# FFN input projection on the tensor engine: contraction split into two 64-row halves on paired PSUM banks, with a new completion semaphore

A Trainium2 kernel in raw Bass, reviewed for correctness before it was run.

## The reference

~~~python
import jax, jax.numpy as jnp
from jax import lax
import numpy as np
D_MODEL = 1024
BATCH = 1
SEQ = 512
DEPTH = 2
N_A_LAYERS = DEPTH // 2
N_B_LAYERS = DEPTH - N_A_LAYERS
D_FF = 2816
RMS_EPS = 1e-6
RWKV_HEAD_DIM = 64
RWKV_HEADS = D_MODEL // RWKV_HEAD_DIM
D_DECAY_LORA = 64
D_AAA_LORA = 64
D_MV_LORA = 32
D_GATE_LORA = 64
GN_EPS = 64e-5
DIL_GROUPS = ((128, 1), (512, 4), (2048, 16))
N_GROUPS = len(DIL_GROUPS)
ATTN_HEAD_DIM = 64
ATTN_HEADS = D_MODEL // ATTN_HEAD_DIM
Q_WIDTH = N_GROUPS * ATTN_HEADS * ATTN_HEAD_DIM
NEG_INF = -1e30
kernel_name = "rwkv7_yoco_dilated_macaron"
def rms_norm(x, g):
    xf = x.astype(jnp.float32)
    y = xf * lax.rsqrt(jnp.mean(xf * xf, axis=-1, keepdims=True) + RMS_EPS)
    return (y * g.astype(jnp.float32)).astype(x.dtype)
def swiglu(h, w_in, w_out):
    gate, up = jnp.split(h @ w_in, 2, axis=-1)
    return (jax.nn.silu(gate) * up) @ w_out
def token_shift(x):
    return jnp.pad(x, ((0, 0), (1, 0), (0, 0)))[:, :-1]
def rwkv7_recurrence(r, decay, k, v, a, b):
    Bsz, T, H, N = r.shape
    def step(S, inp):
        r_t, w_t, k_t, v_t, a_t, b_t = inp
        sa = jnp.einsum('bhij,bhj->bhi', S, a_t)
        S = S * w_t[:, :, None, :] + sa[..., None] * b_t[:, :, None, :] + v_t[..., None] * k_t[:, :, None, :]
        y = jnp.einsum('bhij,bhj->bhi', S, r_t)
        return S, y
    xs = tuple(jnp.moveaxis(t.astype(jnp.float32), 1, 0) for t in (r, decay, k, v, a, b))
    S0 = jnp.zeros((Bsz, H, N, N), jnp.float32)
    _, ys = lax.scan(step, S0, xs)
    return jnp.moveaxis(ys, 0, 1)
def rwkv7_time_mix(h, v_first, vres, mu, w_rkv, w0, w1, w2, a0, a1, a2, g1, g2,
                   k_k, k_a, r_k, ln_w, ln_b, w_o):
    Bsz, T, C = h.shape
    heads = lambda t: t.reshape(Bsz, T, RWKV_HEADS, RWKV_HEAD_DIM)
    xx = token_shift(h) - h
    xr, xw, xk, xv, xa, xg = [h + xx * mu[j] for j in range(6)]
    r = xr @ w_rkv[0]
    k = xk @ w_rkv[1]
    v = xv @ w_rkv[2]
    w = -jax.nn.softplus(-(w0 + jnp.tanh(xw @ w1) @ w2)) - 0.5
    decay = jnp.exp(-jnp.exp(w.astype(jnp.float32)))
    if vres is None:
        v_first = v
    else:
        v0, v1, v2 = vres
        v = v + (v_first - v) * jax.nn.sigmoid(v0 + (xv @ v1) @ v2)
    a = jax.nn.sigmoid(a0 + (xa @ a1) @ a2)
    g = jax.nn.sigmoid(xg @ g1) @ g2
    kk = heads(k * k_k).astype(jnp.float32)
    kk = kk / jnp.maximum(jnp.linalg.norm(kk, axis=-1, keepdims=True), 1e-12)
    k = k * (1.0 + (a - 1.0) * k_a)
    rh, kh, vh = heads(r), heads(k), heads(v)
    y = rwkv7_recurrence(rh, heads(decay), kh, vh, -kk, kk * heads(a))
    mean = jnp.mean(y, axis=-1, keepdims=True)
    var = jnp.mean(jnp.square(y - mean), axis=-1, keepdims=True)
    y = ((y - mean) * lax.rsqrt(var + GN_EPS)).reshape(Bsz, T, C) * ln_w + ln_b
    bonus = jnp.sum(rh * kh * r_k, axis=-1, keepdims=True) * vh
    y = y.astype(h.dtype) + bonus.reshape(Bsz, T, C)
    return (y * g) @ w_o, v_first
def dilated_group_attention(q, k, v, window, dilation):
    Bsz, T, H, Dh = q.shape
    blk = window // dilation
    Tp = -(-T // window) * window
    M = Tp // dilation
    NB = M // blk
    def to_blocks(t):
        t = jnp.pad(t, ((0, 0), (0, Tp - T), (0, 0), (0, 0)))
        t = t.reshape(Bsz, M, dilation, H, Dh).transpose(0, 2, 1, 3, 4)
        return t.reshape(Bsz, dilation, NB, blk, H, Dh)
    def with_prev(t):
        prev = jnp.pad(t, ((0, 0), (0, 0), (1, 0), (0, 0), (0, 0), (0, 0)))[:, :, :-1]
        return jnp.concatenate([prev, t], axis=3)
    def from_blocks(t):
        t = t.reshape((Bsz, dilation, M) + t.shape[4:])
        t = jnp.swapaxes(t, 1, 2).reshape((Bsz, Tp) + t.shape[3:])
        return t[:, :T]
    qb, kb, vb = to_blocks(q), to_blocks(k), to_blocks(v)
    ks, vs = with_prev(kb), with_prev(vb)
    s = jnp.einsum('brnqhd,brnkhd->brnhqk', qb, ks).astype(jnp.float32)
    qi = jnp.arange(blk)[:, None]
    kj = jnp.arange(2 * blk)[None, :]
    band = (kj >= qi) & (kj <= qi + blk)
    mask = band[None] & ((jnp.arange(NB)[:, None, None] > 0) | (kj >= blk)[None])
    s = jnp.where(mask[None, None, :, None], s, NEG_INF)
    m = jnp.max(s, axis=-1, keepdims=True)
    p = jnp.exp(s - m)
    l = jnp.sum(p, axis=-1, keepdims=True)
    o = jnp.einsum('brnhqk,brnkhd->brnqhd', p / l, vs.astype(jnp.float32))
    lse = jnp.swapaxes((m + jnp.log(l))[..., 0], -1, -2)
    return from_blocks(o), from_blocks(lse)
def shared_kv(x, kv_norm, w_kv, k_gain):
    Bsz, T, _ = x.shape
    kv = (rms_norm(x, kv_norm) @ w_kv).reshape(Bsz, T, 2, N_GROUPS, ATTN_HEADS, ATTN_HEAD_DIM)
    k = rms_norm(kv[:, :, 0], k_gain[:, None, :])
    return k, kv[:, :, 1]
def dilated_attention_mixer(h, k_sh, v_sh, w_q, q_gain, w_o):
    Bsz, T, _ = h.shape
    q = (h @ w_q).reshape(Bsz, T, N_GROUPS, ATTN_HEADS, ATTN_HEAD_DIM)
    q = rms_norm(q, q_gain[:, None, :]) * ATTN_HEAD_DIM ** -0.5
    outs, lses = [], []
    for g, (win, dil) in enumerate(DIL_GROUPS):
        o, lse = dilated_group_attention(q[:, :, g], k_sh[:, :, g], v_sh[:, :, g], win, dil)
        outs.append(o)
        lses.append(lse)
    alpha = jax.nn.softmax(jnp.stack(lses, axis=0), axis=0)
    o = jnp.sum(alpha[..., None] * jnp.stack(outs, axis=0), axis=0)
    return o.reshape(Bsz, T, ATTN_HEADS * ATTN_HEAD_DIM).astype(h.dtype) @ w_o
def setup_inputs(seed: int = 0) -> dict:
    key = jax.random.key(seed)
    ks = iter(jax.random.split(key, 40))
    f32 = jnp.float32
    D, F, NA, NB = D_MODEL, D_FF, N_A_LAYERS, N_B_LAYERS
    H, N = RWKV_HEADS, RWKV_HEAD_DIM
    def nrm(shape, scale):
        return jax.random.normal(next(ks), shape, f32) * scale
    def gain(shape):
        return 1.0 + nrm(shape, 0.02)
    def unif(shape, lo, hi):
        return jax.random.uniform(next(ks), shape, f32, lo, hi)
    return {
        "x": nrm((BATCH, SEQ, D), 1.0),
        "ffn_norm": gain((DEPTH, 2, D)),
        "ffn_w_in": nrm((DEPTH, 2, D, 2 * F), D ** -0.5),
        "ffn_w_out": nrm((DEPTH, 2, F, D), F ** -0.5),
        "mix_norm": gain((DEPTH, D)),
        "rwkv_mu": unif((NA, 6, D), 0.0, 1.0),
        "rwkv_w_rkv": nrm((NA, 3, D, D), D ** -0.5),
        "rwkv_w0": unif((NA, D), -5.0, -1.0),
        "rwkv_w1": nrm((NA, D, D_DECAY_LORA), D ** -0.5),
        "rwkv_w2": nrm((NA, D_DECAY_LORA, D), 0.1 * D_DECAY_LORA ** -0.5),
        "rwkv_a0": nrm((NA, D), 0.1),
        "rwkv_a1": nrm((NA, D, D_AAA_LORA), D ** -0.5),
        "rwkv_a2": nrm((NA, D_AAA_LORA, D), 0.5 * D_AAA_LORA ** -0.5),
        "rwkv_v0": 1.0 + nrm((NA - 1, D), 0.1),
        "rwkv_v1": nrm((NA - 1, D, D_MV_LORA), D ** -0.5),
        "rwkv_v2": nrm((NA - 1, D_MV_LORA, D), 0.5 * D_MV_LORA ** -0.5),
        "rwkv_g1": nrm((NA, D, D_GATE_LORA), D ** -0.5),
        "rwkv_g2": nrm((NA, D_GATE_LORA, D), D_GATE_LORA ** -0.5),
        "rwkv_k_k": 0.85 + nrm((NA, D), 0.05),
        "rwkv_k_a": 1.0 + nrm((NA, D), 0.05),
        "rwkv_r_k": nrm((NA, H, N), 0.1),
        "rwkv_ln_w": gain((NA, D)),
        "rwkv_ln_b": nrm((NA, D), 0.02),
        "rwkv_w_o": nrm((NA, D, D), D ** -0.5),
        "kv_norm": gain((D,)),
        "w_kv": nrm((D, 2 * Q_WIDTH), D ** -0.5),
        "k_norm": gain((N_GROUPS, ATTN_HEAD_DIM)),
        "attn_w_q": nrm((NB, D, Q_WIDTH), D ** -0.5),
        "q_norm": gain((NB, N_GROUPS, ATTN_HEAD_DIM)),
        "attn_w_o": nrm((NB, ATTN_HEADS * ATTN_HEAD_DIM, D), (ATTN_HEADS * ATTN_HEAD_DIM) ** -0.5),
    }
def reference(x, ffn_norm, ffn_w_in, ffn_w_out, mix_norm, rwkv_mu, rwkv_w_rkv, rwkv_w0,
              rwkv_w1, rwkv_w2, rwkv_a0, rwkv_a1, rwkv_a2, rwkv_v0, rwkv_v1, rwkv_v2,
              rwkv_g1, rwkv_g2, rwkv_k_k, rwkv_k_a, rwkv_r_k, rwkv_ln_w, rwkv_ln_b, rwkv_w_o,
              kv_norm, w_kv, k_norm, attn_w_q, q_norm, attn_w_o):
    v_first = None
    k_sh = None
    v_sh = None
    for l in range(DEPTH):
        x = x + 0.5 * swiglu(rms_norm(x, ffn_norm[l, 0]), ffn_w_in[l, 0], ffn_w_out[l, 0])
        h = rms_norm(x, mix_norm[l])
        if l < N_A_LAYERS:
            vres = None if l == 0 else (rwkv_v0[l - 1], rwkv_v1[l - 1], rwkv_v2[l - 1])
            y, v_first = rwkv7_time_mix(h, v_first, vres, rwkv_mu[l], rwkv_w_rkv[l], rwkv_w0[l],
                                        rwkv_w1[l], rwkv_w2[l], rwkv_a0[l], rwkv_a1[l], rwkv_a2[l],
                                        rwkv_g1[l], rwkv_g2[l], rwkv_k_k[l], rwkv_k_a[l], rwkv_r_k[l],
                                        rwkv_ln_w[l], rwkv_ln_b[l], rwkv_w_o[l])
        else:
            i = l - N_A_LAYERS
            y = dilated_attention_mixer(h, k_sh, v_sh, attn_w_q[i], q_norm[i], attn_w_o[i])
        x = x + y
        x = x + 0.5 * swiglu(rms_norm(x, ffn_norm[l, 1]), ffn_w_in[l, 1], ffn_w_out[l, 1])
        if l == N_A_LAYERS - 1:
            k_sh, v_sh = shared_kv(x, kv_norm, w_kv, k_norm)
    return x
_drawn_inputs = setup_inputs
def setup_inputs(seed=0):
    import zlib
    import numpy as np
    out = dict(_drawn_inputs(seed))
    spreads = {}
    factors = {'ffn_norm': 3.323,
     'mix_norm': 2.884,
     'rwkv_w1': 8.0,
     'rwkv_w2': 8.0,
     'rwkv_k_k': 3.06,
     'rwkv_ln_w': 5.329,
     'rwkv_ln_b': 5.223,
     'kv_norm': 8.0,
     'k_norm': 8.0,
     'q_norm': 8.0}
    for name, (base, spread) in spreads.items():
        noise = np.random.default_rng([zlib.crc32(name.encode()), seed]).standard_normal(out[name].shape)
        drawn = base * np.exp(spread * noise) if base else spread * noise
        out[name] = __import__('jax').numpy.asarray(drawn.astype(out[name].dtype))
    for name, factor in factors.items():
        out[name] = (out[name] * factor).astype(out[name].dtype)
    return out
~~~

## The kernel before

This version passed the check below.

Parts that the change does not touch are left out, as marked.

~~~python
from contextlib import ExitStack
import numpy as np
import concourse.bass as bass
from concourse import mybir
F32 = mybir.dt.float32
F32R = mybir.dt.float32r
ALU = mybir.AluOpType
ACT = mybir.ActivationFunctionType
AX = mybir.AxisListType
BF16 = mybir.dt.bfloat16
NEG = -1e30
P = 128
SLOTS = 4
LEAD = SLOTS - 1
CHUNK = 1024
KV_PHASE = 3
LEVELS = 6
ORDER = """
    ktok-1.0 btok-1.0 ynorm-2.0 tu+0.0 s-1.0 flip+0.0 gs+0.3 inv-1.0 state-1.3 kp+2.0 z-1.1 kka+1.0
    zs-2.1 decay-2.1 xs+0.3 bkb+2.0 lift+0.1 tw+0.0 zwza+1.0 ta+0.0 uscan+1.0 join+0.1 dec+0.0 zs-2.2
    decay-2.2 state-1.4 gs+0.4 uscan+1.1 s-1.1 kkp+1.0 lift+0.2 z-1.2 inv-1.1 flip+0.1 bkk+2.0 state-1.5
    bsp+0.0 s-1.2 join+0.2 root-3.0 xs+0.4 z-1.3 lift+0.3 bv+0.0 flip+0.2 arr+1.0 s-1.3 state-1.6
# ... lines 23 to 29 left out
EARLY = ("zwza", "tw", "ta", "dec", "undec", "pscan", "uscan", "pend", "tk", "kkp", "kk", "kka", "kp", "ara", "arr",
         "bkb", "bkk", "rk")
SPLIT_AT = ("tw", "dec", "ta", "undec")
WO_TAIL = [(k, m) for k in range(2) for m in (3, 4, 2, 6, 7)] + [(0, 5), (1, 5)] + [(2, m) for m in (3, 4, 2, 6, 7, 5)]
# ... lines 34 to 56 left out
def build(nc, a, out, lo=0, upto=99):
    x_in = a["x"]
    _, T, D = x_in.shape
    KT = D // P
    FF = a["ffn_w_out"].shape[2]
    FT = FF // P
    TB = T // P
    EPS = 1e-6
    GROUPS = FT // 2
    G_CHUNKS = KT // 2
    FFN_CHUNKS = GROUPS * G_CHUNKS + FT
    assert T == 512 and D == 1024 and FT % 2 == 0 and GROUPS % 2 == 1 and (FT - 2) % SLOTS == 0
    ctx = ExitStack()
    with ctx:
        def sb(name, shape, dt=F32):
            return ctx.enter_context(nc.sbuf_tensor(name, shape, dt))
        def sem(name):
            return ctx.enter_context(nc.semaphore(name))
        GN_EPS = 64e-5
        psum = ctx.enter_context(nc.psum_tensor("bank", [P, 8, 512], F32))
        bank = [psum[:, i, :] for i in range(8)]
        def tensors(stack, **shapes):
            return [stack.enter_context(nc.sbuf_tensor(n, [P, *sh], dt)) for n, (sh, dt) in shapes.items()]
        CH, HD = 64, 64
        NC, UNITS = T // CH, 2 * TB
        K_SQ_AT = 3 * KT * P + 32 + KT * (T + 1) + 12 * T
# ... lines 83 to 122 left out
        NG = a["k_norm"].shape[0]
        HEADS = D // HD
# ... lines 125 to 145 left out
        k_dram = nc.dram_tensor("k_dram", (NG, KT, P, T), F32, kind="Internal").ap()
        v_dram = nc.dram_tensor("v_dram", (NG, TB, P, D), F32, kind="Internal").ap()
        PAR = {}
# ... lines 149 to 165 left out
        ROWS_A = P // KT
        def col(name, k):
            return par[:, PAR[name] + k:PAR[name] + k + 1]
        PAR_QK = len(vectors) * KT
        PAR_LOADS = [(PAR["ffn00"], 4, a["ffn_norm"].rearrange("l s d -> (l s d)")),
# ... lines 171 to 173 left out
        PAR_EXT = PAR_QK + 2 * NG
# ... lines 175 to 182 left out
        mix_ready = sem("mix_ready")
        mix_hi_ready = sem("mix_hi_ready")
        mix_lo_ready = sem("mix_lo_ready")
        projected = sem("projected")
        projection_copied = sem("projection_copied")
        mask_step = sem("mask_step")
        masks_ready = sem("masks_ready")
        work_done = sem("work_done")
        work_read = dict(act=sem("work_read_act"), dve=sem("work_read_dve"))
        EVENTS = dict(
            exps=2, scan=4, kk=1, tk=1, kka=1, kp=1, ar=2, bk=2, pend=1, rk=1, bs=1,
            x_odd=1, lift=6, gs=6, join=5, xs=5,
            zv=2, yv=1, kv=1, z=NC - 1, zs=NC, read_out=NC - 1, st=NC - 1, decayed=NC - 2,
            state=NC - 1, y=NC, yt=1, gn=6, tail=2, ysq=1, root=1, bv=1, y_hi=1, y_lo=1)
        S = {name: sem(f"rwkv_{name}") for name in EVENTS}
        squared, norm_summed, norm_root, norm_inv = [sem(n) for n in ("squared", "norm_summed", "norm_root", "norm_inv")]
        v_even_copied, v_odd_copied, sel_ready, resets_ready = [sem(n) for n in (
            "v_even_copied", "v_odd_copied", "sel_ready", "resets_ready")]
        par_landed = sem("par_landed")
        x_landed = [sem(f"x_landed{b}") for b in range(TB)]
        par_turned = sem("par_turned")
        par_ready = sem("par_ready")
        x_turned = sem("x_turned")
        id_zero = sem("id_zero")
        const_ready = sem("const_ready")
        w_landed = [[sem(f"w_landed{i}_{h}") for h in range(2)] for i in range(SLOTS)]
        w_hi_ready = sem("w_hi_ready")
        w_lo_ready = sem("w_lo_ready")
        w_used = sem("w_used")
        x_new = sem("x_new")
        sq_ready = sem("sq_ready")
        ssq_ready = sem("ssq_ready")
        xg_hi_ready = sem("xg_hi_ready")
        xg_lo_ready = sem("xg_lo_ready")
        ms_ready = sem("ms_ready")
        var_ready = sem("var_ready")
        inv_ready = sem("inv_ready")
        root_ready = sem("root_ready")
        diag_ready = sem("diag_ready")
        spread_done = sem("spread_done")
        rstd_ready = sem("rstd_ready")
        rstd_step = sem("rstd_step")
        squares_spread = sem("squares_spread")
        gate_scaled = sem("gate_scaled")
        up_scaled = sem("up_scaled")
        silu_done = sem("silu_done")
        hid_done = sem("hid_done")
        hid_hi_ready = sem("hid_hi_ready")
        hid_lo_ready = sem("hid_lo_ready")
        out_done = sem("out_done")
        y_turned = sem("y_turned")
        y_ready = sem("y_ready")
        y_right_ready = sem("y_right_ready")
        y_stored = sem("y_stored")
        stored = [sem(f"stored{i}") for i in range(2)]
        keys_landed = [[sem(f"keys_landed{i}_{g}") for g in range(3)] for i in range(2)]
        values_landed = [[sem(f"values_landed{i}_{g}") for g in range(3)] for i in range(2)]
        (staged_even, staged_odd, v_even, v_odd, group_normed, group_turned, group_squared, group_summed,
         group_inv, group_var, group_root, gains_ready, attn_mask_step, attn_const, negmax_ready,
         scores_done, p_ready, pv_done, converted, merged, exps_ready, weights_ready,
         w_spread, weighted, o_hi_ready, o_lo_ready, spread_source, picked_done) = [sem(n) for n in (
             "staged_even", "staged_odd", "v_even", "v_odd", "group_normed", "group_turned",
             "group_squared", "group_summed", "group_inv", "group_var", "group_root", "gains_ready", "attn_mask_step",
             "attn_const", "negmax_ready", "scores_done", "p_ready", "pv_done", "converted", "merged",
             "exps_ready", "weights_ready", "w_spread", "weighted", "o_hi_ready", "o_lo_ready", "spread_source", "picked_done")]
        u_copied = [sem(f"u_copied{f}") for f in range(2)]
        turn_done = [sem(f"turn_done{i}") for i in range(2)]
        turn_read = [sem(f"turn_read{i}") for i in range(2)]
        def plus(const, i, step):
            return const if i is None else i * step + const
        def load_chunk(sp, c, halves, i=None, step=0):
            s = c % SLOTS
            if i is not None or c >= SLOTS:
                sp.wait_ge(w_lo_ready, plus(c - SLOTS + 1, i, step))
            for h, (src, place) in enumerate(halves):
                sp.dma_start(place(w_raw[:, s, :]), src).then_inc(w_landed[s][h], 16)
        def row_halves(src):
            return [(src[:, h * 512:(h + 1) * 512], lambda slot, h=h: slot[:, h * 512:(h + 1) * 512])
                    for h in range(2)]
        def column_halves(srcs):
            return [(src, lambda slot, h=h: slot.rearrange("p (kt n) -> p kt n", kt=2)[:, :, h * 256:(h + 1) * 256])
                    for h, src in enumerate(srcs)]
        def split_hi(act, c, i=None, step=0):
            s = c % SLOTS
            for h in range(2):
                act.wait_ge(w_landed[s][h], plus((c // SLOTS + 1) * 16, i, step * 16 // SLOTS))
            if i is not None or c >= SLOTS:
                act.wait_ge(w_used, plus(c - SLOTS + 1, i, step))
            act.activation(w_hi[:, s, :], w_raw[:, s, :], ACT.Copy).then_inc(w_hi_ready, 1)
        def split_lo(pool, c, i=None, step=0):
            s = c % SLOTS
            pool.wait_ge(w_hi_ready, plus(c + 1, i, step))
            pool.tensor_tensor(w_lo[:, s, :], w_raw[:, s, :], w_hi[:, s, :].bitcast(F32),
                               ALU.subtract).then_inc(w_lo_ready, 1)
# ... lines 277 to 284 left out
        def split_lo_run(pool, c, n):
# ... lines 286 to 290 left out
            for u in range(n):
                split_lo(pool, c + u)
        def products(pe, o, s, w0, x_hi, x_lo, start, stop):
            hi, lo = w_hi[:, s, w0:w0 + P], w_lo[:, s, w0:w0 + P]
            pe.matmul(o, hi, x_hi, start=start, stop=False)
            pe.matmul(o, hi, x_lo, start=False, stop=False)
            return pe.matmul(o, lo, x_hi, start=False, stop=stop)
        def products_turned(pe, o, s, w0, x_hi, x_lo, start, stop):
            hi, lo = w_hi[:, s, w0:w0 + 512], w_lo[:, s, w0:w0 + 512]
            pe.matmul(o, x_hi, hi, start=start, stop=False)
            pe.matmul(o, x_lo, hi, start=False, stop=False)
            return pe.matmul(o, x_hi, lo, start=False, stop=stop)
        def place(ph, m):
            return ph["order"].index(m)
        def update_dve(dve, ph):
            u, p, st = ph["update"], ph["prep"], ph["stat"]
            def new_x(i):
                m = ph["order"][i]
                if u == 0:
                    dve.wait_ge(x_turned, i + 1)
                    dve.tensor_copy(x[:, m], bank[m][:, :]).then_inc(x_new, 1)
                    return
                if i == KT - 1:
                    dve.wait_ge(w_used, ph["c0"])
                elif ph["order"] == IN_ORDER:
                    dve.wait_ge(out_done, ph["outs"] + i + 1)
                elif i == 3:
                    dve.wait_ge(w_used, ph["c0"] - G_CHUNKS)
                else:
                    dve.wait_ge(out_done, ph["outs"] + i + 1 - i // 4)
                dve.scalar_tensor_tensor(x[:, m], bank[m][:, :], ph["scale"], x[:, m],
                                         ALU.mult, ALU.add).then_inc(x_new, 1)
            def low(i):
                m = ph["order"][i]
# ... lines 325 to 348 left out
            for i in range(first, KT):
# ... lines 350 to 353 left out
                if ph["ssq"] is not None:
                    add_squares(i)
        def update_act(act, ph, first=0, end=KT):
            u, p, st = ph["x"], ph["prep"], ph["stat"]
            for i in range(first, end):
                m = ph["order"][i]
                act.wait_ge(x_new, KT * u + i + 1)
                if ph["update"] is None:
                    act.wait_ge(w_used, ph["c0"] - QKV_CHUNKS + m // 2 + 1)
                if p is not None:
                    act.activation(xg_hi[:, m], x[:, m], ACT.Copy, scale=col(ph["gain"], m)).then_inc(xg_hi_ready, 1)
                if st is not None:
                    if KT * ph["ssq"] + i >= 2:
# ... lines 367 to 372 left out
        def mean_square_pe(pe, ph, b):
            if b == 0:
                pe.wait_ge(ssq_ready, KT * (ph["ssq"] + 1))
                pe.wait_ge(x_new, KT * (ph["x"] + 1))
            ts = slice(b * P, (b + 1) * P) if b < TB else slice(b - TB, T, TB)
            last = pe.matmul(bank[7][:, b:b + 1], ssq[:, ts], ones[:, 0:1], start=True, stop=True)
            if b == columns(ph) - 1:
                last.then_inc(ms_ready, 1)
        def spread_squares_pe(pe, ph):
            pe.wait_ge(ssq_ready, KT * (ph["ssq"] + 1))
            pe.wait_ge(x_new, KT * (ph["x"] + 1))
            if ph["cols"] is not None:
                pe.wait_ge(var_ready, ph["cols"] + 1)
            pe.matmul(bank[7][:, :], ones[:, :], ssq[:, :], start=True, stop=True).then_inc(squares_spread, 1)
        def rstd_dve(dve, ph):
            n = ph["rstd"]
            dve.wait_ge(squares_spread, n + 1)
            if ph["copied"]:
                dve.wait_ge(lora_scaled, 3)
            dve.tensor_scalar(rstd[:, :], bank[7][:, :], 1.0 / D, EPS, ALU.mult, ALU.add).then_inc(rstd_step, 1)
            dve.wait_ge(rstd_step, 2 * n + 1)
            dve.reciprocal(rstd[:, :], rstd[:, :]).then_inc(rstd_step, 1)
        def rstd_act(act, ph):
            act.wait_ge(rstd_step, 2 * (ph["rstd"] + 1))
            act.activation(rstd[:, :], rstd[:, :], ACT.Sqrt).then_inc(rstd_ready, 1)
        def spread_pe(pe, ph):
            pe.wait_ge(diag_ready, TB)
# ... lines 400 to 420 left out
        PAIRS = GROUPS // 2
        IN_ORDER = tuple(range(KT))
        STEP = 2 * G_CHUNKS
        def peeled(ph):
            return int(ph["nth"] == 0)
        def ffn_load(sp, ph):
            n, c0 = ph["n"], ph["c0"]
            w_in = a["ffn_w_in"][n // 2, n % 2].rearrange("(kt p) (h n) -> p kt h n", p=P, h=2)
            w_out = a["ffn_w_out"][n // 2, n % 2]
            def group(c, g, i=None, js=range(G_CHUNKS)):
                for j in js:
                    load_chunk(sp, c + j, column_halves([
# ... lines 433 to 449 left out
        def ffn_act(act, ph):
            n, c0 = ph["n"], ph["c0"]
            base = ph["nth"] * FT
            def silus(t, i=None):
                for f in range(2):
                    act.wait_ge(gate_scaled, plus(base + t + f + 1, i, 4))
                    act.activation(gate[:, f], gate[:, f], ACT.Silu).then_inc(silu_done, 1)
                for f in range(2):
                    act.wait_ge(hid_done, plus(base + t + f + 1, i, 4))
                    act.activation(hid_hi[:, bass.ds(plus(t + f, i, 4), 1), :], up[:, f:f + 1, :],
                                   ACT.Copy).then_inc(hid_hi_ready, 1)
# ... lines 461 to 477 left out
        def ffn_dve(dve, ph):
            n, c0 = ph["n"], ph["c0"]
            base = ph["nth"] * FT
            def evacuate(t, half, i=None):
                dve.wait_ge(w_used, plus(c0 + G_CHUNKS * (t // 2 + 1), i, STEP))
                for f in range(2):
                    dve.tensor_tensor(gate[:, f], bank[4 * half + f][:, :], rstd[:, :],
                                      ALU.mult).then_inc(gate_scaled, 1)
                for f in range(2):
                    if i is not None or base + t > 0:
                        dve.wait_ge(hid_lo_ready, plus(base + t, i, 4))
                    dve.tensor_tensor(up[:, f], bank[4 * half + 2 + f][:, :], rstd[:, :],
                                      ALU.mult).then_inc(up_scaled, 1)
                for f in range(2):
                    dve.wait_ge(silu_done, plus(base + t + f + 1, i, 4))
                    dve.wait_ge(up_scaled, plus(base + t + f + 1, i, 4))
                    dve.tensor_tensor(up[:, f], gate[:, f], up[:, f], ALU.mult).then_inc(hid_done, 1)
                for f in range(2):
                    dve.wait_ge(hid_hi_ready, plus(base + t + f + 1, i, 4))
                    tile = bass.ds(plus(t + f, i, 4), 1)
                    dve.tensor_tensor(hid_lo[:, tile, :], up[:, f:f + 1, :], hid_hi[:, tile, :].bitcast(F32),
                                      ALU.subtract).then_inc(hid_lo_ready, 1)
            dve.wait_ge(rstd_ready, ph["rstd"] + ph["copied"] + 1)
            if peeled(ph):
                for u in range(2):
                    evacuate(2 * u, u)
            with dve.Fori(peeled(ph), PAIRS) as i:
                for u in range(2):
                    evacuate(2 * u, u, i)
            evacuate(FT - 2, 0)
        def ffn_pool(pool, ph):
            c = ph["c0"] + LEAD
            split_lo_run(pool, c, min(FFN_CHUNKS, CHUNKS - c))
        def ffn_pe(pe, ph):
            n, c0 = ph["n"], ph["c0"]
            base = ph["nth"] * FT
            if ph["update"] is None:
                pe.wait_ge(v_even, 2 * (KEYS_GROUPS - 1))
                pe.wait_ge(v_odd, 2 * (KEYS_GROUPS - 1))
            def group(c, g, half, i=None, first=False):
                for j in range(G_CHUNKS):
                    s = (c + j) % SLOTS
                    pe.wait_ge(w_lo_ready, plus(c + j + 1, i, STEP))
                    if j == 0 and g > 0 and (i is not None or base + g > 1):
                        pe.wait_ge(up_scaled, plus(base + 2 * (g - 1), i, 4))
                    for kk in range(2):
                        k = 2 * j + kk
                        if first:
                            pe.wait_ge(xg_lo_ready, KT * ph["prep"] + place(ph, k) + 1)
                        for m in range(4):
                            if first and k == 0:
                                pe.wait_ge(x_new, KT * ph["x"] + place(ph, m) + 1)
                            if half == 1 and k == 0 and m == 3:
                                pe.wait_ge(rstd_step, 2 * ph["rstd"] + 1)
                            last = products(pe, bank[4 * half + m][:, :], s, kk * 512 + m * P,
                                            xg_hi[:, k], xg_lo[:, k], k == 0, k == KT - 1)
                        if first and ph["stat"] is not None and j == 2 and kk == 0:
                            spread_squares_pe(pe, ph)
                    last.then_inc(w_used, 1)
            group(c0, 0, 0, first=True)
            if ph["update"] is None:
                pe.wait_ge(v_even, 2 * KEYS_GROUPS)
                pe.wait_ge(v_odd, 2 * KEYS_GROUPS)
            if peeled(ph):
                for u in range(2):
                    group(c0 + G_CHUNKS * (u + 1), u + 1, 1 - u)
            with pe.Fori(peeled(ph), PAIRS) as i:
                for u in range(2):
                    group(c0 + G_CHUNKS * (u + 1), u + 1, 1 - u, i)
            c1 = c0 + GROUPS * G_CHUNKS
            def rows(c, k, order, start=False, stop=False, i=None):
                s = c % SLOTS
                pe.wait_ge(w_lo_ready, plus(c + 1, i, SLOTS))
                tile = bass.ds(plus(k, i, SLOTS), 1)
                for m in order:
                    if start:
                        pe.wait_ge(up_scaled, base + FT - (2 if m >= 4 else 0))
                        pe.wait_ge(hid_lo_ready, base + FT - 2)
                    last = products(pe, bank[m][:, :], s, m * P, hid_hi[:, tile, :], hid_lo[:, tile, :],
                                    start, stop)
                    if stop and m < KT - 1:
                        last.then_inc(out_done, 1)
                last.then_inc(w_used, 1)
            rows(c1, 0, [4, 5, 6, 7, 0, 1, 2, 3], start=True)
            with pe.Fori(0, (FT - 2) // SLOTS) as i:
                for u in range(SLOTS):
                    if u == SLOTS - 1:
                        pe.wait_ge(hid_lo_ready, base + FT)
                    rows(c1 + 1 + u, 1 + u, range(KT), i=i)
            rows(c1 + FT - 1, FT - 1, range(KT), stop=True)
        def start_load(sp, load_chunks):
            for b in range(TB):
                sp.dma_start(x_rows[:, b, :], x_in[0, b * P:(b + 1) * P, :]).then_inc(x_landed[b], 16)
            load_chunks(range(1))
            for first, n, v in PAR_LOADS:
                sp.dma_start(par_rows[first % P:first % P + n * KT, first // P, :],
                             v.rearrange("(k p) -> k p", p=P)).then_inc(par_landed, 16)
            for i, v in enumerate((a["k_norm"], a["q_norm"][0])):
                row = PAR_QK - P + i * NG
                for half in range(2):
                    sp.dma_start(par_rows[row:row + NG, 1, half * HD:(half + 1) * HD], v).then_inc(par_landed, 16)
            load_chunks(range(1, G_CHUNKS))
        def start_pool(pool):
# ... lines 581 to 585 left out
        def start_pe(pe):
# ... lines 587 to 593 left out
            pe.wait_ge(par_landed, 16 * (len(PAR_LOADS) + 4))
            pe.wait_ge(x_new, 2)
            rows_b = PAR_EXT - P
            pe.transpose(bank[0][:, 0:P], par_rows[:, 0, :], ident[:, :]).then_inc(par_turned, 1)
# ... lines 598 to 605 left out
        HD = 64
        PAIRS_H = D // P
        CH = 64
        NC = T // CH
        UNITS = 2 * TB
        MIX_W, MIX_A, MIX_G, MIX_K, MIX_R, MIX_V = 1, 4, 5, 2, 0, 3
        MIXES = [MIX_K, MIX_R, MIX_V]
        MIX_TILES = len(MIXES) * KT
        RING = 4
        RWKV_CONSTS = 6 + 9 + 1
        FIRST_BANKS = (3, 4, 6, 7, 5, 0, 2, 1)
        DECAY = float(np.exp(-0.5))
# ... lines 618 to 621 left out
        HALF = 7 * KT + NG
# ... lines 623 to 642 left out
        def mix_hi_act(act, n, c0):
            s = n % RING
            act.wait_ge(mix_ready, n + 1)
            if n >= RING:
                act.wait_ge(w_used, c0 + n - RING + 1)
            act.activation(mix_hi[:, s], mixed[:, s], ACT.Copy).then_inc(mix_hi_ready, 1)
        def mix_lo_dve(dve, n):
# ... lines 650 to 669 left out
        def before_rwkv_dve(dve, ph):
# ... lines 671 to 680 left out
            scale_lora_dve(dve)
            dve.wait_ge(w_used, ph["c0"] - FT)
            dve.memset(h[:, :, 0:1], 0.0).then_inc(rwkv_const, 1)
        def before_rwkv_act(act, ph):
            act.wait_ge(par_ready, 2)
            act.activation(stat[:, 3, 0:1], ones[:, 0:1], ACT.Sqrt)
        def rwkv_load(sp, ph):
            c0 = ph["c0"]
            for k in range(LEAD):
                load_chunk(sp, c0 + k, row_halves(a["rwkv_w_rkv"][0, 1, k * P:(k + 1) * P, :]))
            sp.wait_ge(w_used, c0 - FT)
            for (_, own), name in zip(lora_places(1), ("rwkv_w1", "rwkv_a1", "rwkv_g1")):
                sp.dma_start(own, a[name][0].rearrange("(k p) n -> p k n", p=P)).then_inc(lora_landed, 16)
            sp.wait_ge(x_new, KT * (ph["x"] + 1))
            sp.dma_start(lora2[0:HD, 0], a["rwkv_w2"][0]).then_inc(lora_landed, 16)
            sp.dma_start(lora2[HD:P, 0], a["rwkv_a2"][0]).then_inc(lora_landed, 16)
            sp.dma_start(lora2[HD:P, 1], a["rwkv_g2"][0]).then_inc(lora_landed, 16)
            for i, w in enumerate([1, 0, 2]):
                for k in range(0 if i else LEAD, KT):
                    load_chunk(sp, c0 + i * KT + k, row_halves(a["rwkv_w_rkv"][0, w, k * P:(k + 1) * P, :]))
            sp.wait_ge(w_used, c0 + 3 * KT)
            for hh in range(2):
                src = a["rwkv_ln_w"][0].rearrange("(q h d) -> h q d", h=2, d=HD)[hh].unsqueeze(0)
# ... lines 704 to 717 left out
        def norms_dve(dve):
            dve.wait_ge(norm_root, 1)
            dve.tensor_scalar(inorms, inorms, 1e-12, None, ALU.max).then_inc(norm_inv, 1)
            dve.wait_ge(norm_inv, 1)
            dve.reciprocal(inorms, inorms).then_inc(norm_inv, 1)
        def rwkv_project_act(act, ph):
# ... lines 724 to 726 left out
            act.wait_ge(spread_done, 1)
            act.activation(rstd[:, :], bank[5][:, :], ACT.Copy).then_inc(rstd_ready, 1)
            mix_act(act, 0, c0)
            for t in range(MIX_TILES):
# ... lines 731 to 766 left out
        def copy_values_act(act, c0):
            for m in range(8):
                if m < 7:
                    act.wait_ge(projected, 14 + m + 1)
                else:
                    act.wait_ge(w_used, c0 + 3 * KT)
                for dst, src in value_halves(m, 0):
                    act.activation(dst, src, ACT.Copy).then_inc(v_even_copied, 1)
        def copy_values_dve(dve, c0):
            for m in range(8):
                if m < 7:
                    dve.wait_ge(projected, 14 + m + 1)
                else:
                    dve.wait_ge(w_used, c0 + 3 * KT)
                for dst, src in value_halves(m, 1):
                    dve.tensor_copy(dst, src).then_inc(v_odd_copied, 1)
# ... lines 783 to 789 left out
        def lora_scale_dve(dve):
            for n, (dst, b) in enumerate(((lora_u[:, 0], 0), (k_sq[:, 0], 2), (k_sq[:, 1], 1))):
                dve.wait_ge(lora_summed, (1, 3, 2)[n])
                dve.tensor_tensor(dst, bank[b][:, :], rstd[:, :], ALU.mult).then_inc(lora_scaled, 1)
            dve.wait_ge(lora_scaled, 2)
            dve.tensor_tensor(lora_u[:, 0, 1:T], lora_u[:, 0, 1:T], k_sq[:, 0, 0:T - 1], ALU.add).then_inc(lora_added, 1)
# ... lines 796 to 799 left out
        def copy_projection(act, i, c0):
            for m in range(8):
                if m < 7:
                    act.wait_ge(projected, 7 * i + m + 1)
                else:
                    act.wait_ge(w_used, c0 + KT * (i + 1))
                act.activation((k_all, r_all)[i][:, m], bank[m][:, :], ACT.Copy).then_inc(projection_copied, 1)
        def rwkv_project_dve(dve, ph):
# ... lines 808 to 842 left out
        def rwkv_project_pe(pe, ph):
            c0 = ph["c0"]
            pe.wait_ge(rwkv_const, RWKV_CONSTS)
            for k in range(KT):
                for n, (b, w) in enumerate(((0, lora_wa[:, 0, k]), (1, lora_g[:, k]), (2, lora_wa[:, 1, k]))):
                    pe.wait_ge(x_new, KT * ph["x"] + (n if k == 0 else k) + 1)
                    last = pe.matmul(bank[b][:, :], w, x[:, k], start=k == 0, stop=k == KT - 1)
                    if k == KT - 1:
# ... lines 851 to 876 left out
            for i in range(2):
                for k in range(KT):
                    row(i, k, FIRST_BANKS if i == k == 0 else range(8)).then_inc(w_used, 1)
            pe.wait_ge(lora_landed, 16 * 6)
            pe.wait_ge(projection_copied, 8 + 2)
# ... lines 882 to 891 left out
            for k in range(3):
                row(2, k, (0,)).then_inc(w_used, 1)
            for k in range(3, KT):
                row(2, k, range(8)).then_inc(w_used, 1)
        steps = rwkv_steps(PAIRS_H, NC)
        WORK = dict(zwza=["zw", "za"], kkp=["kk"], bsp=["bs"], un=["ub", "uk"], tu=["btok", "ktok"], ba=["ba0", "ba1"],
# ... lines 898 to 902 left out
        WORK_BANKS, SCAN_BANKS = (0, 1, 2), (0, 1)
# ... lines 904 to 914 left out
        READS = dict(act=dict(tw=["zw"], ta=["za"], bs=["bs"], btok=["btok"], ktok=["ktok"], baa=["ba0"], ys=["yt"],
# ... lines 916 to 931 left out
        def work_full(eng, q, *names):
            if q >= 0:
                eng.wait_ge(work_done, max(work_at[q, w] for w in names) + 1)
        def read_work(ins, q, w):
            ins.then_inc(work_read[read_at[q, w][0]], 1)
# ... lines 937 to 954 left out
        LEVEL_BANK = 3
# ... lines 956 to 966 left out
        def zwza_pe(pe, q, _):
            work_free(pe, q, "zw")
            work_free(pe, q, "za")
            pe.matmul(work_bank(q, "zw")[:, :], lora2[0:HD, 0, q * P:(q + 1) * P], lora_u[0:HD, 0],
                      start=True, stop=True).then_inc(work_done, 1)
            pe.matmul(work_bank(q, "za")[:, :], lora2[HD:P, 0, q * P:(q + 1) * P], lora_u[HD:P, 0],
                      start=True, stop=True).then_inc(work_done, 1)
        def tw_act(act, q, _):
            work_full(act, q, "zw")
# ... lines 976 to 1011 left out
        def kkp_pe(pe, q, _):
# ... lines 1013 to 1016 left out
            pe.matmul(work_bank(q, "kk")[:, :], sel[0:HD, q, :], inorms_padded,
                      start=True, stop=True).then_inc(work_done, 1)
        def kk_dve(dve, q, _):
            work_full(dve, q, "kk")
# ... lines 1021 to 1386 left out
        def gp_pe(pe, q, _):
            work_free(pe, q, "gate")
            pe.matmul(work_bank(q, "gate")[:, :], lora2[HD:P, 1, q * P:(q + 1) * P], lora_u[HD:P, 1],
                      start=True, stop=True).then_inc(work_done, 1)
        def ys_act(act, q, _):
            work_full(act, q, "yt")
# ... lines 1393 to 1407 left out
        STEP_PE = dict(zwza=zwza_pe, kkp=kkp_pe, bsp=bsp_pe, un=un_pe, tu=tu_pe,
                       lift=lift_pe, flip=flip_pe, join=join_pe, ba=ba_pe, open=open_pe, z=z_pe, s=s_pe, ytp=ytp_pe,
                       gp=gp_pe)
        STEP_ACT = dict(tw=tw_act, ta=ta_act, dec=dec_act, undec=undec_act, pend=pend_act, tk=tk_act, decay=decay_act, bs=bs_act,
                        btok=btok_act, ktok=ktok_act, inv=inv_act, baa=bax_act, zs=zs_act, yt=yt_act, ysq=ysq_act,
                        root=root_act, ys=ys_act, yhi=yhi_act)
        STEP_DVE = dict(pscan=pscan_dve, uscan=uscan_dve, kk=kk_dve, kka=kka_dve, ara=ara_dve,
                        arr=arr_dve, amb=amb_dve, amk=amk_dve, gs=gs_dve, xs=xs_dve, bad=bax_dve, state=state_dve,
                        ysum=ysum_dve, ycen=ycen_dve, yvar=yvar_dve, ynorm=ynorm_dve, weigh_last=weigh_dve, joined_last=joined_dve, yg=yg_dve, ylo_last=ylast_dve)
        STEP_POOL = dict(kp=kp_pool, bkb=bkb_pool, bkk=bkk_pool, rk=rk_pool, odd=odd_pool, bv=bv_pool, weigh=weigh_pool, joined=joined_pool, ylo=ylo_pool)
# ... lines 1418 to 1464 left out
        def rwkv_dve(dve, ph):
            rwkv_project_dve(dve, ph)
            copy_values_dve(dve, ph["c0"])
            dve.wait_ge(w_used, ph["c0"] + 3 * KT)
            for kind, q, n in steps:
                if kind in STEP_DVE:
# ... lines 1471 to 1491 left out
        def rwkv_pe(pe, ph):
# ... lines 1493 to 1519 left out
            for k in range(SLOTS):
                wo_rows(k, late).then_inc(w_used, 1)
            for k in range(SLOTS, KT):
                wo_rows(k, range(KT)).then_inc(w_used, 1)
        COLS = 512
        HALVES = D // COLS
        QKV_CHUNKS = KT // 2
        KEYS_GROUPS = NG * HALVES
# ... lines 1528 to 1533 left out
        KV_GROUPS = [(kind, g, hf) for gs in ((0,), tuple(range(1, NG))) for kind in "kv" for g in gs for hf in range(HALVES)]
        Q_GROUPS = [("q", g, hf) for g in range(NG) for hf in range(HALVES)]
        NORMED = {("k", g, hf): g * HALVES + hf for g in range(NG) for hf in range(HALVES)}
# ... lines 1537 to 1570 left out
        def regroup_act(act, ph, gi, j):
            if gi != first_regrouped(ph) - 1:
                return
            act.wait_ge(w_used, ph["c0"] + gi * QKV_CHUNKS + j + 1)
            for k in (2 * j, 2 * j + 1):
                act.activation(regrouped(xg_hi[:, k]), strided(x[:, k]), ACT.Copy,
                               scale=col(ph["gain"], k)).then_inc(xg_hi_ready, 1)
        def regroup_dve(dve, ph, gi):
            if gi != first_regrouped(ph) - 1:
                return
            for k in range(KT):
                dve.wait_ge(xg_hi_ready, KT * ph["prep2"] + k + 1)
                dve.scalar_tensor_tensor(regrouped(xg_lo[:, k]), strided(x[:, k]), col(ph["gain"], k),
                                         regrouped(xg_hi[:, k].bitcast(F32)), ALU.mult, ALU.subtract).then_inc(xg_lo_ready, 1)
        def banks_free(pe, ph, gi, b):
            if gi < 2:
# ... lines 1587 to 1601 left out
        def qkv_pe(pe, ph):
            for gi, grp in enumerate(ph["groups"]):
                for j in range(QKV_CHUNKS):
                    c = ph["c0"] + gi * QKV_CHUNKS + j
                    pe.wait_ge(w_lo_ready, c + 1)
                    for kk in range(2):
# ... lines 1608 to 1612 left out
                        for b in range(TB):
                            if k == 0:
                                if gi == 0:
                                    pe.wait_ge(x_new, KT * ph["x"] + b + 1)
                                banks_free(pe, ph, gi, b)
                                if gi == 1 and b == TB - 1:
                                    pe.wait_ge(var_ready, ph["cols"] + 1)
                                    if ph["groups"] is KV_GROUPS:
                                        pe.wait_ge(rstd_step, 2 * ph["rstd"] + 1)
                            ts = slice(b * P, (b + 1) * P)
                            last = products_turned(pe, bank[4 * (gi % 2) + b][:, :], c % SLOTS, kk * COLS,
                                                   xg_hi[:, k, ts], xg_lo[:, k, ts], k == 0, k == KT - 1)
                            if gi == 0 and j == 2:
                                mean_square_pe(pe, ph, kk * TB + b)
                    last.then_inc(w_used, 1)
                    if gi == 0 and j == 3 and ph["groups"] is KV_GROUPS:
                        spread_squares_pe(pe, ph)
# ... lines 1630 to 1638 left out
        def qkv_act(act, ph):
            act.wait_ge(root_ready, ph["cols"] + 1)
            for gi, (kind, g, hf) in enumerate(ph["groups"]):
# ... lines 1642 to 1649 left out
                if last_group and "then_prep" in ph:
                    update_act(act, ph["then_prep"])
                act.wait_ge(w_used, end)
                if kind == "v":
                    n = g * HALVES + hf
# ... lines 1655 to 1684 left out
        def qkv_dve(dve, ph):
# ... lines 1686 to 1690 left out
            for gi, (kind, g, hf) in enumerate(ph["groups"]):
# ... lines 1692 to 1695 left out
                if kind == "v":
                    dve.wait_ge(w_used, end)
                    dve.wait_ge(stored[gi % 2], 16 * stores_before(ph, gi))
                    for b in range(1, TB, 2):
# ... lines 1700 to 1738 left out
        def qkv_pool(pool, ph):
# ... lines 1740 to 1744 left out
            steps = attn_mask_steps(pool)
            pool.wait_ge(x_new, KT * (ph["x"] + 1))
            for t in range(max(n, len(steps))):
                if t < n:
# ... lines 1749 to 1754 left out
        UNITS_A = [(q, f, half) for q in range(PAIRS_H) for f in range(2) for half in range(2)]
        NU = len(UNITS_A)
        WO_ORDER = (4, 5, 6, 7, 0, 1, 2, 3)
# ... lines 1758 to 1771 left out
        MASK_STEPS = 4 + TB
# ... lines 1773 to 1792 left out
        ATTN_CONSTS = 4 + 16
# ... lines 1794 to 1796 left out
        def attn_load(sp, ph):
            qkv_load(sp, ph)
            for j in range(SLOTS):
                load_wo(sp, ph, j)
            sp.wait_ge(w_used, ph["c0"] + len(Q_GROUPS) * QKV_CHUNKS)
            for q in range(PAIRS_H):
                if q >= 2:
# ... lines 1804 to 1883 left out
        BATCHES = ((0, HEADS - 2, 0, 7), (HEADS - 2, HEADS, 2 * HEADS - 4, 3))
# ... lines 1885 to 1928 left out
        def attn_pe(pe, ph):
# ... lines 1930 to 1948 left out
            def wo_row(j, kk, k, m0):
# ... lines 1950 to 1955 left out
                if kk == 1:
                    last.then_inc(w_used, 1)
            for q in range(2):
                spread_weights_pe(pe, q)
# ... lines 1960 to 2022 left out
        def negmax_dve(dve, i):
            q, f, half = UNITS_A[i]
            for hh in range(2):
                dve.wait_ge(scores_done, 2 * i + hh + 1)
                dve.tensor_reduce(sums[:, f, 2 * half:2 * half + 2, 0, 2 * q + hh],
                                  score_bank(i, hh)[:, :].rearrange("p (b k) -> p b k", b=2),
                                  AX.X, ALU.max, negate=True).then_inc(negmax_ready, 1)
        def attn_dve(dve, ph):
            qkv_dve(dve, ph)
# ... lines 2032 to 2079 left out
        STORES = ((0, 4), (4, 6), (6, 8))
# ... lines 2081 to 2152 left out
        CHUNKS = c
# ... lines 2154 to 2200 left out
_INS = ["x", "ffn_norm", "ffn_w_in", "ffn_w_out", "mix_norm", "rwkv_mu", "rwkv_w_rkv", "rwkv_w0", "rwkv_w1",
        "rwkv_w2", "rwkv_a0", "rwkv_a1", "rwkv_a2", "rwkv_g1", "rwkv_g2", "rwkv_k_k", "rwkv_k_a", "rwkv_r_k",
        "rwkv_ln_w", "rwkv_ln_b", "rwkv_w_o", "kv_norm", "w_kv", "k_norm", "attn_w_q", "q_norm", "attn_w_o"]
def kernel(**inputs):
# ... lines 2205 to 2208 left out
    for name in _INS:
        arrays[f"in_{name}"] = np.ascontiguousarray(inputs[name])
        args[name] = nc.dram_tensor(f"in_{name}", arrays[f"in_{name}"].shape, F32, kind="ExternalInput").ap()
    out = nc.dram_tensor("out_x", inputs["x"].shape, F32, kind="ExternalOutput").ap()
# ... lines 2213 to 2215 left out
~~~

## The change

The FFN input projection should use the PE array as two 64-row tiles. Partitions 0–63 of the contraction feed one PSUM bank while partitions 64–127 feed the bank two places away, and later units swap the two. A new semaphore `rows_done`, together with `w_used`, keeps each unit behind the unit two before it, so the two row tiles never write one bank at once. The three hi/lo product terms and all handshakes with the other engines stay as they were.

~~~diff
--- before.py
+++ after.py
@@ -224,8 +224,9 @@
         rstd_step = sem("rstd_step")
         squares_spread = sem("squares_spread")
         gate_scaled = sem("gate_scaled")
         up_scaled = sem("up_scaled")
+        rows_done = sem("rows_done")
         silu_done = sem("silu_done")
         hid_done = sem("hid_done")
         hid_hi_ready = sem("hid_hi_ready")
         hid_lo_ready = sem("hid_lo_ready")
@@ -523,15 +524,27 @@
                     for kk in range(2):
                         k = 2 * j + kk
                         if first:
                             pe.wait_ge(xg_lo_ready, KT * ph["prep"] + place(ph, k) + 1)
-                        for m in range(4):
-                            if first and k == 0:
-                                pe.wait_ge(x_new, KT * ph["x"] + place(ph, m) + 1)
-                            if half == 1 and k == 0 and m == 3:
-                                pe.wait_ge(rstd_step, 2 * ph["rstd"] + 1)
-                            last = products(pe, bank[4 * half + m][:, :], s, kk * 512 + m * P,
-                                            xg_hi[:, k], xg_lo[:, k], k == 0, k == KT - 1)
+                        for i_m in range(4):
+                            chunk, u = (ph["nth"] * GROUPS + g) * G_CHUNKS + j, 4 * kk + i_m
+                            if u == 1 and (i is not None or c + j > 0):
+                                pe.wait_ge(w_used, plus(c + j, i, STEP))
+                            elif u != 1 and (i is not None or 7 * chunk + u > 0):
+                                pe.wait_ge(rows_done, plus(7 * chunk + max(u - 1, 0), i, 7 * STEP))
+                            for m in (i_m, (i_m + 2) % 4):
+                                if first and k == 0:
+                                    pe.wait_ge(x_new, KT * ph["x"] + place(ph, m) + 1)
+                                if half == 1 and k == 0 and m == 3:
+                                    pe.wait_ge(rstd_step, 2 * ph["rstd"] + 1)
+                            for w, h in ((w_hi, xg_hi), (w_hi, xg_lo), (w_lo, xg_hi)):
+                                for part, m in ((slice(0, HD), i_m), (slice(HD, P), (i_m + 2) % 4)):
+                                    w0 = kk * 512 + m * P
+                                    last = pe.matmul(bank[4 * half + m][:, :], w[part, s, w0:w0 + P], h[part, k],
+                                                     start=k == 0 and i_m < 2 and w is w_hi and h is xg_hi,
+                                                     stop=k == KT - 1 and i_m >= 2 and w is w_lo, skip_group_check=True)
+                            if i_m < 3 or kk == 0:
+                                last.then_inc(rows_done, 1)
                         if first and ph["stat"] is not None and j == 2 and kk == 0:
                             spread_squares_pe(pe, ph)
                     last.then_inc(w_used, 1)
             group(c0, 0, 0, first=True)
~~~

## The check

The check is the build for the chip, then a run in the instruction-level simulator with its race detector on. The run must end, and the outputs must be finite and agree with the reference within bounds. The ways it can end:

A. it passes
B. a data race: two accesses to the same memory (SBUF, PSUM or DRAM) that nothing orders, a PSUM bank conflict among them
C. a semaphore race: a wait that different increments can meet, or an increment or clear that is not ordered with a wait and can change what the wait sees
D. deadlock or hang: instructions wait on each other for ever, whether the build finds the cycle, the simulator stops, or the run times out
E. NaN or inf turns up in an output or on the way
F. wrong values: finite, but they differ from the reference by more than the check allows
G. a read of memory that was never written or still holds another tile's data, or an access out of bounds
H. the build refuses the kernel: no space, an operand or instruction that the hardware rules do not allow, or a check of the builder such as low-precision accumulation
I. the chip stops the program with an error

## The review, before the run

**Coverage of the sum.** In unit `i_m`, rows 0–63 go to bank `i_m` and rows 64–127 to bank `(i_m + 2) % 4`.
- Over `i_m` = 0..3 the low halves visit banks 0,1,2,3 and the high halves 2,3,0,1. Each bank gets each half once per `k`.
- The three pairs `(w_hi, xg_hi), (w_hi, xg_lo), (w_lo, xg_hi)` match `products`.
- Shapes are [64,128] by [64,512], starting at partition 0 or 64. `zwza_pe` already uses such slices.

**Start and stop.**
- `start` needs `k == 0`, `i_m < 2` and the hi·hi term. Unit 0 opens banks 0 and 2, and unit 1 opens 1 and 3. Units 2 and 3 revisit them without `start`, so no partial sum is lost.
- `stop` falls on the `w_lo` term of units 2 and 3, which is the last write to each bank.

**Row-tile collisions on a bank.** This is the main hazard. The PSUM page of the Trainium skill says two PE writes from different row tiles into one bank and quadrant collide unless software orders them. Number the units of a chunk `u = 4*kk + i_m`. The bank pairs alternate {0,2}, {1,3}, so units u and u−1 are disjoint, while u and u−2 share banks with the halves swapped.
- Units 2..7 wait for `rows_done` ≥ 7·chunk + u − 1, so units 0..u−2 are finished.
- Unit 0 waits for 7·chunk, which includes unit 6 of the previous chunk.
- Unit 1 must follow the previous chunk's unit 7. That unit increments `w_used` instead of `rows_done`, and unit 1 waits for `w_used` ≥ c + j.

**Counts.**
- `if i_m < 3 or kk == 0` gives seven increments per chunk.
- `chunk = (nth*GROUPS + g)*G_CHUNKS + j` counts FFN input chunks only, 44 per FFN. The maximum is 7·176 = 1232.
- One loop trip is two groups, eight chunks or 56 increments, and `7 * STEP` is 56. The peeled trips pass `i=None` with literal `g`, and the loop then starts at 1.
- At chunk 0, units 0 and 1 skip their waits.
- Each new wait names an earlier PE instruction, so no cycle arises. Only PE increments `rows_done`.

**One increment per unit.** `last` is the high-half matmul, so the low half before it is covered only by in-order completion. The TensorE page states that matmuls complete in program order and that one increment on the last tile is sound. The old code also signalled only the last matmul of a chunk.

**Other engines.**
- Banks 0–3 at phase start: `x_new` is now awaited for m = 0 and 2 before unit 0, then 1 and 3 before unit 1. Each wait still precedes the first write to its bank. `x_new` comes from the update, which needs only earlier PE work.
- Bank 7: `rstd_step` is awaited at `i_m` = 1, before the opening write.
- DVE evacuation waits for `w_used` at group end, and bank reuse still waits for `up_scaled`.
- `spread_squares_pe` writes bank 7 during group 0, which uses banks 0–3.
- Weight slots are still released by the chunk's last matmul through `w_used`.
- Output rows wait for `up_scaled` before touching any bank.

**Names.** `h`, `w`, `u` and `part` are local to `group`, so the outer tensor `h` is not disturbed. `w is w_hi` compares the same objects.

**Numerics.** Only the order of the fp32 additions changes.

**Build.** One semaphore is added. The visible code holds roughly 150, with some out of view. The PE loop now needs about 64 more register-valued waits, which should be short-lived. `skip_group_check=True` must be a known argument.

**Least trusted place.** It is the single `last.then_inc(rows_done, 1)` covering both row tiles. If the race detector treated row tiles as separate lanes, the low half would be unordered. The documented completion order closes this.

Chances: A 76%, B 10%, C 2%, D 2%, E 1%, F 2%, G 1%, H 5%, I 1%.

Forecast: A

## The result

The version passed the check. It also gave the right result on a Trainium2 chip.

## An earlier try

An earlier version of this change failed with a data race:

~~~text
PsumBankConflict: PSUM bank conflict (core 0): PE WRITE(bank) and the earlier PE WRITE(bank) both use PSUM bank 2, partitions 0-31, and nothing orders them: the earlier instruction is PE instruction #40 and engine PE is only synchronized with PE instructions through #34. PSUM collision: two Tensor Engine matmuls from different row tiles (stationary operands at SBUF partitions 64 and 0, tiling mode 64x128) write the same PSUM bank quadrant (partitions 0-127 and 0-127) without ordering. The PE array runs different row tiles of one tiling mode concurrently; on trn2 this is NRT error 1004 (PSUM_COLLISION) at 4 or more fp32 columns per matmul and silently wrong sums at 1-2 columns. Order the two with a semaphore wait, or put them on different banks. (neuron-cc's scheduler fences such pairs, in a pass concourse does not run; Tile serializes the accesses to each PSUM bank.)
Prior Instruction I-7723 :  PE Matmult out=[dt.float32@bank_set+1024:[[4096, 128], [1, 512]]] in=[dt.float32r@xg_hi_set+262144:[[4096, 64], [1, 512]], dt.float32r@w_lo_set+262400:[[4096, 64], [1, 128]]] start_tensor_calc=False stop_tensor_calc=False tile_size=(64, 128) tile_position=(64, 0) 
[cut]
~~~

From that version to this one:

~~~diff
--- before.py
+++ after.py
@@ -219,18 +219,19 @@
         inv_ready = sem("inv_ready")
         root_ready = sem("root_ready")
         diag_ready = sem("diag_ready")
         spread_done = sem("spread_done")
         rstd_ready = sem("rstd_ready")
         rstd_step = sem("rstd_step")
         squares_spread = sem("squares_spread")
         gate_scaled = sem("gate_scaled")
         up_scaled = sem("up_scaled")
+        rows_done = sem("rows_done")
         silu_done = sem("silu_done")
         hid_done = sem("hid_done")
         hid_hi_ready = sem("hid_hi_ready")
         hid_lo_ready = sem("hid_lo_ready")
         out_done = sem("out_done")
         y_turned = sem("y_turned")
         y_ready = sem("y_ready")
         y_right_ready = sem("y_right_ready")
         y_stored = sem("y_stored")
@@ -519,29 +520,36 @@
                     s = (c + j) % SLOTS
                     pe.wait_ge(w_lo_ready, plus(c + j + 1, i, STEP))
                     if j == 0 and g > 0 and (i is not None or base + g > 1):
                         pe.wait_ge(up_scaled, plus(base + 2 * (g - 1), i, 4))
                     for kk in range(2):
                         k = 2 * j + kk
                         if first:
                             pe.wait_ge(xg_lo_ready, KT * ph["prep"] + place(ph, k) + 1)
                         for i_m in range(4):
+                            chunk, u = (ph["nth"] * GROUPS + g) * G_CHUNKS + j, 4 * kk + i_m
+                            if u == 1 and (i is not None or c + j > 0):
+                                pe.wait_ge(w_used, plus(c + j, i, STEP))
+                            elif u != 1 and (i is not None or 7 * chunk + u > 0):
+                                pe.wait_ge(rows_done, plus(7 * chunk + max(u - 1, 0), i, 7 * STEP))
                             for m in (i_m, (i_m + 2) % 4):
                                 if first and k == 0:
                                     pe.wait_ge(x_new, KT * ph["x"] + place(ph, m) + 1)
                                 if half == 1 and k == 0 and m == 3:
                                     pe.wait_ge(rstd_step, 2 * ph["rstd"] + 1)
                             for w, h in ((w_hi, xg_hi), (w_hi, xg_lo), (w_lo, xg_hi)):
                                 for part, m in ((slice(0, HD), i_m), (slice(HD, P), (i_m + 2) % 4)):
                                     w0 = kk * 512 + m * P
                                     last = pe.matmul(bank[4 * half + m][:, :], w[part, s, w0:w0 + P], h[part, k],
                                                      start=k == 0 and i_m < 2 and w is w_hi and h is xg_hi,
                                                      stop=k == KT - 1 and i_m >= 2 and w is w_lo, skip_group_check=True)
+                            if i_m < 3 or kk == 0:
+                                last.then_inc(rows_done, 1)
                         if first and ph["stat"] is not None and j == 2 and kk == 0:
                             spread_squares_pe(pe, ph)
                     last.then_inc(w_used, 1)
             group(c0, 0, 0, first=True)
             if ph["update"] is None:
                 pe.wait_ge(v_even, 2 * KEYS_GROUPS)
                 pe.wait_ge(v_odd, 2 * KEYS_GROUPS)
             if peeled(ph):
                 for u in range(2):
~~~

## Which parts matter

Each of these was run through the same check:

- the change without its part at lines 527 to 533 (from `for m in range(4):`) of the kernel before: passed the check

## Why

**The hazard.** Each unit of the new loop runs two 64-row tiles, rows 0–63 into bank `i_m` and rows 64–127 into bank `(i_m + 2) % 4`, each plus `4 * half`. With `half` 0, unit 0 writes banks 0 and 2, unit 1 banks 1 and 3, unit 2 banks 2 and 0. So, within a group, a unit and the one two before it write the same banks from swapped row tiles.

**What the earlier try decides.** It had the same matmuls and no `rows_done`. The check refused a PE write to bank 2 after I-7723. That instruction reads `w_lo_set+262400`. With rows of 4096, this is partition 64, offset 256, so slot 0, `kk = 0`, `m = 2`: the last matmul of unit 0 in a chunk with `j = 0`. The later stationary operand starts at partition 0. In this loop the next unit that writes bank 2 from there is unit 2. Program order on PE did not count as order between row tiles.

**What closes it.** Unit 2 now waits for `7 * chunk + max(u - 1, 0)`, one increment past the earlier chunks, which is unit 0's own. Seven of eight units increment, by `if i_m < 3 or kk == 0:`. For u = 2..7 the wait of 7·chunk + u − 1 covers units 0..u−2.

**Across chunks.** Unit 0 waits for 7·chunk, which includes the previous chunk's unit 6, within a group on the same two banks. Unit 1 must follow the previous unit 7, whose last matmul increments `w_used`. It therefore uses `pe.wait_ge(w_used, plus(c + j, i, STEP))`.

**Loop trips.** FT is 22, GROUPS 11 and STEP 8. One trip is two groups, eight chunks and 56 increments, which matches `7 * STEP`. The FFN number enters through `ph["nth"] * GROUPS`.

Small slips would break this, each not run:
- Incrementing in all eight units no longer matches the waits, which still count seven.
- Scaling the trip by `7 * G_CHUNKS` adds 28 instead of 56, which lets later waits pass too early, a bank conflict again.
- Giving unit 1 the `rows_done` formula misses the previous unit 7.

**One increment for two tiles.** `last` is the rows 64–127 matmul; the rows 0–63 one stands just before it. The passing run shows that the detector takes this increment as covering both. The TensorE page of the Trainium skill agrees: matmuls complete in program order, and one increment on the last is sound.

**The sum.** `start=k == 0 and i_m < 2 and w is w_hi and h is xg_hi` opens each bank once, in unit 0 or 1. Units 2 and 3 come back without `start`. Had they set it, the bank's written bits would be cleared and the first half's sum overwritten (not run).

**Other engines.** The `x_new` and `rstd_step` waits still precede the unit that first writes the bank. Evacuation still waits for the group's `w_used`, and bank reuse for `up_scaled`.

**What stays open.** The run without lines 527 to 533 restores the old loop and leaves an unused semaphore. It shows only that the declaration is harmless. No run removes a single wait, so the need for the unit 0 and unit 1 waits across chunks rests on counting.

## On a chip

The version also gave the right result on a Trainium2 chip, so a right result there was observed and not only inferred from the simulator. One thing the simulator pass and that run leave open is speed: no timing is shown, so whether two concurrent 64-row tiles gain more than the added waits cost is unknown.

## The review in hindsight

The forecast of A was right. The deciding step was numbering the units and seeing that "u and u−2 share banks with the halves swapped", then matching seven increments per chunk and 56 per trip against each wait. That is the very pair the earlier try reported, unit 0 against unit 2 on bank 2.

The review also named the right place of least trust, the single increment for both row tiles, and closed it with the documented completion order. The pass confirms that the detector accepts it.

One supporting argument was weak. "The old code also signalled only the last matmul of a chunk" says little, because the old matmuls used all 128 rows and had no concurrent row tiles. Program-order completion carries the point alone.

The build risks were left as likelihoods: the semaphore total was an estimate, and `skip_group_check` was not checked against a builder. The run settled both.

## What to carry to other kernels

When a matmul is split into row tiles, program order on the tensor engine is not enough for two row tiles of one tiling mode that write one PSUM bank and quadrant: list the (row tile, bank, quadrant) triples and put a semaphore wait or an explicit drain between any two different row tiles that share a bank and quadrant. Alternating bank pairs lets a unit wait on the unit two before it instead of the one just before it. If one unit per chunk signals a different semaphore, check that the unit depending on it waits on that one, and that the per-trip multiplier equals the true count of increments.
